# A change to a kernel

A Trainium2 kernel in raw Bass. Each change is traced through the code before it is run; then its result is given, and at the end why.

## The inputs

From the reference program:

~~~python
D_MODEL = 1024
BATCH = 1
SEQ = 256
DEPTH = 1
DEC_BATCH = 8
DEC_SEQ = 1
PAST_LEN = 1024
PAGE_SIZE = 128
D_MIX = D_MODEL
HEAD_DIM = 64
POOL_WIDTH = D_MIX // 4
POOL_WINDOWS = (2, 4, 8, 16)
POOL_GROUP = POOL_WIDTH // len(POOL_WINDOWS)
POOL_BUF = max(POOL_WINDOWS) - 1
MOBA_WIDTH = D_MIX // 2
MOBA_HEADS = MOBA_WIDTH // HEAD_DIM
MOBA_BLOCK = 256
MOBA_TOPK = 3
MOBA_Q_CHUNK = 32
MEM_WIDTH = D_MIX - POOL_WIDTH - MOBA_WIDTH
MEM_HEADS = MEM_WIDTH // HEAD_DIM
MEM_LEN = 256
ROT_DIM = HEAD_DIM // 4
ROPE_THETA = 500000.0
D_FF = 2816
RMS_EPS = 1e-6
IN_COLS = POOL_WIDTH + 3 * MOBA_WIDTH + MEM_WIDTH
kernel_name = "hymba_pool_moba_memxattn_macaron_step"
_drawn_inputs = setup_inputs
def setup_inputs(seed: int = 0) -> dict:
    key = jax.random.key(seed)
    ks = jax.random.split(key, 32)
    n_pages = PAST_LEN // PAGE_SIZE
    n_used = DEC_BATCH * n_pages
    n_phys = n_used + n_used // 4
    f32 = jnp.float32
    def nrm(k, shape, scale=1.0):
        return jax.random.normal(k, shape, f32) * scale
    def gain(k, shape):
        return 1.0 + 0.05 * jax.random.normal(k, shape, f32)
    page_table = jax.random.permutation(ks[8], n_phys)[:n_used].reshape(DEC_BATCH, n_pages).astype(jnp.int32)
    return {
        "x_prompt": nrm(ks[0], (BATCH, SEQ, D_MODEL)),
        "x_sample": nrm(ks[1], (DEC_BATCH, DEC_SEQ, D_MODEL)),
        "mem_prompt": nrm(ks[2], (BATCH, MEM_LEN, D_MODEL)),
        "cache_k": nrm(ks[3], (DEPTH, n_phys, PAGE_SIZE, MOBA_HEADS, HEAD_DIM)),
        "cache_v": nrm(ks[4], (DEPTH, n_phys, PAGE_SIZE, MOBA_HEADS, HEAD_DIM)),
        "cache_mem_k": nrm(ks[5], (DEPTH, DEC_BATCH, MEM_LEN, MEM_HEADS, HEAD_DIM)),
        "cache_mem_v": nrm(ks[6], (DEPTH, DEC_BATCH, MEM_LEN, MEM_HEADS, HEAD_DIM)),
        "state_pool": nrm(ks[7], (DEPTH, DEC_BATCH, POOL_BUF, POOL_WIDTH)),
        "page_table": page_table,
        "ffn1_norm": gain(ks[9], (DEPTH, D_MODEL)),
        "ffn1_w_in": nrm(ks[10], (DEPTH, D_MODEL, 2 * D_FF), D_MODEL ** -0.5),
        "ffn1_w_out": nrm(ks[11], (DEPTH, D_FF, D_MODEL), D_FF ** -0.5),
        "mix_norm": gain(ks[12], (DEPTH, D_MODEL)),
        "w_in": nrm(ks[13], (DEPTH, D_MODEL, IN_COLS), D_MODEL ** -0.5),
        "pool_w": nrm(ks[14], (DEPTH, len(POOL_WINDOWS), POOL_GROUP, POOL_GROUP), POOL_GROUP ** -0.5),
        "pool_scale": 1.0 + 0.1 * jax.random.normal(ks[15], (DEPTH, POOL_WIDTH), f32),
        "q_norm": gain(ks[16], (DEPTH, HEAD_DIM)),
        "k_norm": gain(ks[17], (DEPTH, HEAD_DIM)),
        "mem_norm": gain(ks[18], (DEPTH, D_MODEL)),
        "mem_w_kv": nrm(ks[19], (DEPTH, D_MODEL, 2 * MEM_WIDTH), D_MODEL ** -0.5),
        "mem_q_norm": gain(ks[20], (DEPTH, HEAD_DIM)),
        "mem_k_norm": gain(ks[21], (DEPTH, HEAD_DIM)),
        "w_out": nrm(ks[22], (DEPTH, D_MIX, D_MODEL), D_MIX ** -0.5),
        "ffn2_norm": gain(ks[23], (DEPTH, D_MODEL)),
        "ffn2_w_in": nrm(ks[24], (DEPTH, D_MODEL, 2 * D_FF), D_MODEL ** -0.5),
        "ffn2_w_out": nrm(ks[25], (DEPTH, D_FF, D_MODEL), D_FF ** -0.5),
    }
def setup_inputs(seed=0):
    import zlib
    import numpy as np
    out = dict(_drawn_inputs(seed))
    spreads = {}
    factors = {'q_norm': 8.0, 'mem_q_norm': 8.0, 'ffn2_norm': 3.218}
    for name, (base, spread) in spreads.items():
        noise = np.random.default_rng([zlib.crc32(name.encode()), seed]).standard_normal(out[name].shape)
        drawn = base * np.exp(spread * noise) if base else spread * noise
        out[name] = __import__('jax').numpy.asarray(drawn.astype(out[name].dtype))
    for name, factor in factors.items():
        out[name] = (out[name] * factor).astype(out[name].dtype)
    return out
~~~

## The kernel

This version passes the check below. Parts that the changes do not touch are left out, as marked.

~~~python
from contextlib import ExitStack
import concourse.bass as bass
from concourse import mybir
import numpy as np
F32 = mybir.dt.float32
F32R = mybir.dt.float32r
BF16 = mybir.dt.bfloat16
I32 = mybir.dt.int32
ALU = mybir.AluOpType
ACT = mybir.ActivationFunctionType
AX = mybir.AxisListType
ds = bass.ds
P = 128
D = 1024
KT = D // P
DFF = 2816
HT = DFF // P
NS = 8
NP = 256
N = NS + NP
POOL, MOBA, MEM = 256, 512, 256
HD = 64
MH, CH = MOBA // HD, MEM // HD
PAST, PAGE, BLOCK = 1024, 128, 256
PAGES = PAST // PAGE
# ... lines 26 to 33 left out
RING = 4
U_MEM = 0
U_FFN1 = U_MEM + 4
U_WIN = U_FFN1 + 3 * HT
U_MIX = U_WIN + 16
U_FFN2 = U_MIX + KT
U_END = U_FFN2 + 3 * HT
# ... lines 41 to 46 stand in the diff
KV_STREAM = ([("k", b) for b in range(NS)] + [("mk", 0)] + [("v", b) for b in range(4)] + [("mv", 0)] +
             [("v", b) for b in range(4, NS)])
KV_AT = {kb: n for n, kb in enumerate(KV_STREAM)}
GP_PAGES = 6
def shape_constants():
# ... lines 52 to 55 left out
    pos = np.concatenate([np.arange(NP), np.full(P, PAST)]).astype(np.float32).reshape(3, P)
# ... lines 57 to 82 left out
def layer(nc, a):
    ctx = ExitStack()
    with ctx:
        cursor = [1152]
        def place(name, shape, dt=F32, at=None):
            size = 4 * int(np.prod(shape[1:]))
            if at is None:
                at = cursor[0]
                cursor[0] += -(-size // 64) * 64
            return nc.alloc_sbuf_tensor_at(name, list(shape), dt, offset=at)
        def sem(name):
            return ctx.enter_context(nc.semaphore(name))
        raw = place("raw", [P, RING, 1024])
        w_hi = place("w_hi", [P, RING, 1024], F32R)
        w_lo = place("w_lo", [P, RING, 1024], F32R)
        xT = place("xT", [P, KT, N])
        x_hi = place("x_hi", [P, KT, N], F32R)
        x_lo_at = cursor[0]
        x_lo = place("x_lo", [P, KT, N], F32R)
        rows = place("rows", [32, PAST + 8], at=x_lo_at)
        probT = place("probT", [P, 2, 2 * NP], at=x_lo_at + 4160)
# ... lines 104 to 109 stand in the diff
        rstd = place("rstd", [P, N])
        rot = place("rot", [P, 4, 2, MH * HALF_ROT], at=cursor[0])
        sg = place("sg", [P, 2, N])
        p_cols = place("p_cols", [P, 2, PAGES, 32], at=cursor[0])
        h_tmp = place("h_tmp", [P, 2, N])
# ... lines 115 to 118 left out
        ones = place("ones", [P, P])
        gains = place("gains", [P, 34])
# ... lines 121 to 152 left out
        at = [region]
# ... lines 154 to 160 left out
        memT = over("memT", [P, KT, NP])
        m_hi = over("m_hi", [P, KT, NP], F32R)
        m_lo = over("m_lo", [P, KT, NP], F32R)
        g_rows = over("g_rows", [34, P])
        at[0] = region
        qp = over("qp", [P, 2, 512])
        kp = over("kp", [P, 2, 512])
        vp = over("vp", [P, 2, 512])
        up = over("up", [P, 2, 512])
# ... lines 170 to 173 left out
        qT = over("qT", [P, 4, NP])
        kT = over("kT", [P, 4, NP])
        qmT = over("qmT", [P, 2, NP])
        mkT = over("mkT", [P, 2, NP])
# ... lines 178 to 180 left out
        bank = [banks[:, i, :] for i in range(8)]
# ... lines 182 to 184 left out
        raw_loaded = [sem(f"raw_loaded{i}") for i in range(RING)]
# ... lines 186 to 188 left out
        g_turned, gains_ready = sem("g_turned"), sem("gains_ready")
        m_turned, memT_ready = sem("m_turned"), sem("memT_ready")
        x_turned, res_ready = sem("x_turned"), sem("res_ready")
        sq_ready, ss_ready, root_ready, rstd_ready = sem("sq_ready"), sem("ss_ready"), sem("root_ready"), sem("rstd_ready")
        xn_ready, xhi_ready, xlo_ready = sem("xn_ready"), sem("xhi_ready"), sem("xlo_ready")
# ... lines 194 to 196 left out
        proj_done, proj_evac = sem("proj_done"), sem("proj_evac")
        vec_step = sem("vec_step")
        var_ready, sqh_ready, sd_ready, nrm_ready = sem("var_ready"), sem("sqh_ready"), sem("sd_ready"), sem("nrm_ready")
        qb_psum, qb_ready, gp_done, k_used, v_used = sem("qb_psum"), sem("qb_ready"), sem("gp_done"), sem("k_used"), sem("v_used")
        qk_turned, qkT_ready = sem("qk_turned"), sem("qkT_ready")
# ... lines 202 to 224 left out
        def kv_wait(eng, kind, b):
            n = KV_AT[(kind, b)]
            eng.wait_ge(kv_loaded[n % KV_SLOTS], kv_level(n))
# ... lines 228 to 231 left out
        def y_rows(eng, g):
            eng.wait_ge(y_turned, g + 1)
            if g < 2:
                dst, src = kv[0:NS, 0, g * 512:(g + 1) * 512], bank[g][0:NS, :]
            else:
                dst, src = kv[:, 1, (g - 2) * 512:(g - 1) * 512], bank[g][:, :]
            if eng is act_engine[0]:
                eng.activation(dst, src, ACT.Copy).then_inc(y_ready, 1)
            else:
                eng.tensor_copy(dst, src).then_inc(y_ready, 1)
        act_engine = [None]
        TURN_BANKS = (0, 1, 2, 0, 2, 3)
        PV_ORDER = (0, 2, 1)
        PV_USED = {0: 4, 2: 5, 1: 9}
# ... lines 246 to 256 stand in the diff
            def load_unit(n0, j, i, src):
                n = n0 + j
                if not (isinstance(i, int) and n + 4 * i < RING):
                    sp.wait_ge(lo_ready, 4 * i + n - RING + 1)
                sp.dma_start(raw[:, n % RING, :].rearrange("p (k c) -> p k c", k=src.shape[1]), src)\
                    .then_inc(raw_loaded[n % RING], 16)
            def ffn_in_units(f, lo, hi):
                n0 = (U_FFN1, U_FFN2)[f]
                with sp.Fori(lo, hi) as i:
# ... lines 266 to 279 left out
            def load_kv(n):
                kind, b = KV_STREAM[n]
                if n >= KV_SLOTS:
# ... lines 283 to 285 left out
                    else:
                        sp.wait_ge(v_used, V_ORDER.index(wb if was == "v" else "mem") + 1)
# ... lines 288 to 313 left out
            for dst, name in ((rope, "rope"), (samp, "samp"), (delta, "delta"), (back, "back"), (rank, "rank"),
                              (causal, "causal"), (band, "band")):
                sp.dma_start(dst[:], a[name]).then_inc(c_loaded, 16)
            sp.dma_start(ext[NS:P, :], a["state_pool"][0].rearrange("b j c -> (b j) c")).then_inc(c_loaded, 16)
            sp.wait_ge(const_set, 1)
            for g in range(4):
                lo = HD * (g % 2)
                sp.dma_start(pool_wd[lo:lo + HD, g // 2, lo:lo + HD], a["pool_w"][0, g]).then_inc(poolw_loaded, 16)
            sp.dma_start(a["state_out"][0, :, 0:BUF - 1, :], a["state_pool"][0, :, 1:BUF, :]).then_inc(stored, 16)
            sp.wait_ge(pg_loaded, 16)
            for s, (lo, hi) in enumerate(((0, 5), (5, 8), (8, 11))):
# ... lines 325 to 333 stand in the diff
                    return
                sp.wait_ge(lo_ready, U_WIN + r - RING + 1)
                dst = raw[:, (U_WIN + r) % RING, :].rearrange("p (k c) -> p k c", k=2)
                last = POOL + 3 * MOBA
                sp.dma_start(dst[:, :, 0:256], w_in[:, 2 * j:2 * j + 2, 0:256]).then_inc(raw_loaded[(U_WIN + r) % RING], 16)
                sp.dma_start(dst[:, :, 256:512], w_in[:, 2 * j:2 * j + 2, last:last + 256])\
                    .then_inc(raw_loaded[(U_WIN + r) % RING], 16)
# ... lines 341 to 351 left out
            sp.wait_ge(nrm_ready, 7)
            sp.wait_ge(proj_evac, 12)
            sp.dma_start(a["k_out"][0, 0].rearrange("(t p) h d -> p t (h d)", p=P), kp[:]).then_inc(mid_stored, 16)
# ... lines 355 to 359 left out
            sp.dma_start(a["buf_out"][0, 0], up[P - BUF:P, 1, 0:POOL]).then_inc(mid_stored, 16)
            sp.dma_start(a["ks_out"][0, :, 0].rearrange("b h d -> b (h d)"), ks[:]).then_inc(mid_stored, 16)
            sp.dma_start(a["vs_out"][0, :, 0].rearrange("b h d -> b (h d)"), vs[:]).then_inc(mid_stored, 16)
            sp.dma_start(a["state_out"][0, :, BUF - 1, :], us[:, 0:POOL]).then_inc(mid_stored, 16)
# ... lines 364 to 374 left out
        def _(pool):
            pool.memset(pool_wd[:], 0.0).then_inc(const_set, 1)
# ... lines 377 to 382 stand in the diff
                    slot = kv_wait(pool, "k", b)
                    k_rows = kv[:, slot, 0:GP_PAGES * 512].rearrange("p (t c) -> p t c", c=512)
                    pool.tensor_tensor(k_rows, k_rows, qb[:, b % QB, :].unsqueeze(1).to_broadcast([P, GP_PAGES, 512]),
                                       ALU.mult).then_inc(gp_done, 1)
                else:
                    g = b - NS
                    slot = kv_wait(pool, "mk", 0)
# ... lines 390 to 395 stand in the diff
                n = n0 + j
                act.wait_ge(raw_loaded[n % RING], raw_level(n, i))
                if not (isinstance(i, int) and n + 4 * i < RING):
# ... lines 399 to 405 stand in the diff
                    act.activation(tmp[:, m, 0:cols], src[:, m, :], ACT.Square).then_inc(sq_ready, 1)
            def norm_root(inst, cols, bk):
# ... lines 408 to 417 stand in the diff
            def table(func, k):
                act.activation(dummy[:, k:k + 1], dummy[:, 3:4], func)
            def ffn(f):
# ... lines 421 to 425 left out
                        split(n0 + 3 + 2 * s, 0, i)
                        silu(f, i * 2 + s, s)
# ... lines 428 to 433 stand in the diff
            def head_squares(inst, buf):
                if inst:
                    act.wait_ge(var_ready, inst)
                act.activation(sq_h[0:buf.shape[0], 0:buf.shape[1], 0:buf.shape[2]], buf, ACT.Square).then_inc(sqh_ready, 1)
            def evac(nb_, tts=range(3)):
                for tt in tts:
                    if tt < 2:
                        act.wait_ge(proj_done, 2 * nb_ + tt + 1)
                    else:
                        act.wait_ge(w_used, U_WIN + 4 * nb_ + 4)
                    src = bank[3 * (nb_ % 2) + tt]
                    if tt == 0:
                        act.activation((qs, ks, vs, us)[nb_][:], src[0:NS, :], ACT.Copy).then_inc(proj_evac, 1)
                    else:
                        act.activation((qp, kp, vp, up)[nb_][:, tt - 1, :], src[:, :], ACT.Copy).then_inc(proj_evac, 1)
            def queries(b):
# ... lines 450 to 452 left out
                act.activation(qb[:, b % QB, :], bank[6][:, :], ACT.Copy).then_inc(qb_ready, 1)
# ... lines 454 to 456 left out
            for g in range(4):
                act.wait_ge(m_turned, g + 1)
                act.activation(memT[:, 2 * g:2 * g + 2, :].rearrange("p k c -> p (k c)"), bank[g][:, :], ACT.Copy)\
# ... lines 460 to 484 stand in the diff
            head_squares(0, qs[:].unsqueeze(1))
            split(U_WIN + 4)
            head_sd(0, NS, MH)
            split(U_WIN + 5)
            split(U_WIN + 6)
            queries(0)
            split(U_WIN + 7)
            evac(0, [1, 2])
            queries(1)
            act.wait_ge(proj_evac, 3)
# ... lines 495 to 503 left out
            act.wait_ge(proj_evac, 6)
# ... lines 505 to 511 left out
            split(U_WIN + 14)
            queries(5)
            split(U_WIN + 15)
# ... lines 515 to 519 left out
            head_squares(4, mem_kv[:, :, 0:256])
            head_sd(4, P, 2 * CH)
# ... lines 522 to 540 stand in the diff
                        act.activation(sg[:, pr, :], bank[4 + pr][:, 0:N], ACT.Copy).then_inc(pooled_ready, 1)
                    for pr in range(2):
                        act.wait_ge(pool_psum, pr + 1)
                        act.activation(tmp[:, pr, :], bank[4 + pr][:, 0:N], ACT.Copy, scale=gains[:, 32 + pr:33 + pr])\
                            .then_inc(pool_ready, 1)
                elif what == "HA":
# ... lines 547 to 550 left out
                    for h in range(2):
                        for t in range(2):
                            n = keys_of(k, t)
                            act.activation(prob[:, h, t, 0:n], bank[h][:, t * NP:t * NP + n], ACT.Exp, scale=SCALE,
                                           bias=nb[:, k % 2, h, t:t + 1], accum_out=sm[:, k % 2, h, t:t + 1]).then_inc(exp_done, 1)
                elif what == "HB":
                    act.wait_ge(pT_psum, k + 1)
                    if k:
# ... lines 559 to 564 stand in the diff
                    if k + 2 < NS + 4:
                        queries(k + 2)
                elif what == "SA":
# ... lines 568 to 570 left out
                    if k < 2:
                        act.activation(rows[:, 0:512], bank[4][0:32, :], ACT.Copy).then_inc(rows_ready, 1)
                        act.activation(rows[:, 512:1024], bank[(5, 6)[k]][0:32, :], ACT.Copy).then_inc(rows_ready, 1)
                        act.activation(rows[:, 1024:1025], bank[7][0:32, 256:257], ACT.Copy).then_inc(rows_ready, 1)
                    else:
                        act.activation(rows[:, 0:NP], bank[4][0:32, 0:NP], ACT.Copy).then_inc(rows_ready, 1)
# ... lines 577 to 581 left out
                elif what == "SD":
                    act.wait_ge(p_psum, k + 1)
                    if k < 2:
                        act.activation(p_cols[:, k % 2, :, :].rearrange("p t c -> p (t c)"), bank[4][:, 0:256], ACT.Copy)\
                            .then_inc(pcols_ready, 1)
                        act.activation(p_own8[:, k, :], bank[7][0:NS, 320:352], ACT.Copy).then_inc(pcols_ready, 1)
# ... lines 588 to 590 left out
                elif what == "Y":
                    act.wait_ge(v_used, PV_USED[k])
                    act.activation(y_rows_s[:], bank[5][:, :], ACT.Copy).then_inc(yr_ready, 1)
# ... lines 594 to 596 left out
            for m in range(KT):
                act.activation(x_hi[:, m, :], tmp[:, m, :], ACT.Copy).then_inc(cat_hi, 1)
            table(ACT.Sqrt, 1)
            for r in range(2, KT + 2):
# ... lines 601 to 607 stand in the diff
        @block.vector
        def _(vec):
# ... lines 610 to 614 left out
            def split(n0, j=0, i=0):
                n = n0 + j
# ... lines 617 to 637 stand in the diff
                        vec.wait_ge(out_done, (KT - 1) * inst + idx + 1)
                    else:
                        vec.wait_ge(w_used, last + 1)
                    vec.scalar_tensor_tensor(out=xT[:, m, :], in0=bank[m][:, 0:N], scalar=weight, in1=xT[:, m, :],
                                             op0=ALU.mult, op1=ALU.add).then_inc(res_ready, 1)
# ... lines 643 to 661 left out
            def heads_var(inst, nrows, nt, nh):
                vec.wait_ge(sqh_ready, inst + 1)
                if inst:
                    vec.wait_ge(sd_ready, inst)
# ... lines 666 to 669 left out
            def heads_scale(inst, buf, nt, nh, gain, rope_at):
                nrows = buf.shape[0]
                vec.wait_ge(sd_ready, inst + 1)
                chain(vec.reciprocal(rs_h[0:nrows, 0:nt * nh], sd_h[0:nrows, 0:nt * nh]))
                heads = buf.rearrange("p t (h d) -> p t h d", d=HD)
                for step in range(2):
                    for t in range(nt):
# ... lines 677 to 679 left out
                        if step and rope_at is None and t == nt - 1:
                            one.then_inc(nrm_ready, 1)
# ... lines 682 to 699 left out
                vec.tensor_tensor(x2, r[2], r[3], ALU.add).then_inc(nrm_ready, 1)
            def own_keys(hf):
# ... lines 702 to 706 left out
                vec.tensor_tensor(own_e[:], delta[:, 4 * hf:4 * hf + 4, :], own8[:].unsqueeze(1).to_broadcast([NS, 4, MH]),
                                  ALU.mult).then_inc(own_ready, 1)
            def key_logits(b):
                if b < NS:
                    slot = kv_wait(vec, "k", b)
                    vec.wait_ge(qb_ready, b + 1)
                    part = kv[:, slot, GP_PAGES * 512:PAGES * 512].rearrange("p (t c) -> p t c", c=512)
# ... lines 714 to 718 left out
                    part = kv[:, slot, 0:GP_PAGES * 512].rearrange("p (t h d) -> p t h d", d=HD, h=MH)
                    vec.tensor_reduce(logits[:, 0:GP_PAGES, b, :], part, AX.X, ALU.add).then_inc(k_used, 1)
# ... lines 721 to 729 left out
            vec.tensor_copy(gains[:], bank[4][:, 0:34]).then_inc(gains_ready, 1)
            for m in range(KT):
# ... lines 732 to 745 stand in the diff
            vec.tensor_copy(mem_kv[:, 1, :], bank[5][:, :]).then_inc(gu_free, 1)
            ffn(0)
            for r in range(2):
# ... lines 749 to 755 stand in the diff
            vec.tensor_copy(causal_b[:], causal[:]).then_inc(mask_ready, 1)
            heads_var(0, NS, 1, MH)
            split(U_WIN + 4)
            heads_scale(0, qs[:].unsqueeze(1), 1, MH, 0, 2)
            for r in range(5, 8):
                split(U_WIN + r)
            key_logits(0)
            split(U_WIN + 8)
            heads_var(1, P, 2, MH)
            split(U_WIN + 9)
# ... lines 766 to 778 left out
            split(U_WIN + 14)
            split(U_WIN + 15)
# ... lines 781 to 785 left out
            heads_scale(4, mem_kv[:, :, 0:256], 2, CH, 3, None)
            heads_var(5, NS, 1, CH)
# ... lines 788 to 794 stand in the diff
                    vec.wait_ge(sc_ready, k + 1)
                    if k < MH // 2:
                        vec.tensor_reduce(mx[:, k % 2, :, 0], banks[:, 0:2, 0:P], AX.X, ALU.max).then_inc(vec_step, 1)
                        chained[0] += 1
                        chain(vec.tensor_reduce(mx[:, k % 2, :, 1], banks[:, 0:2, NP:2 * NP], AX.X, ALU.max))
                    else:
                        chain(vec.tensor_reduce(mx[:, k % 2], banks[:, 0:2, :].rearrange("p h (t c) -> p h t c", t=2), AX.X, ALU.max))
                    vec.tensor_scalar(nb[:, k % 2], mx[:, k % 2], -SCALE, None, ALU.mult).then_inc(nb_ready, 1)
                elif what == "HB":
# ... lines 804 to 814 left out
                elif what == "SB":
# ... lines 816 to 830 left out
                    vec.tensor_scalar(stats[:, 15:16], stats[:, 14:15], -SCALE, None, ALU.mult).then_inc(smn_ready, 1)
# ... lines 832 to 844 left out
                elif what == "Y":
                    vec.wait_ge(yr_psum, PV_ORDER.index(k) + 1)
                    for two in range(2):
                        r = slice(HD * two, HD * two + HD)
                        if k < 2:
                            for b4 in range(4):
                                first = b4 * (P + MH) + two
                                some = vec.tensor_copy(tmp[r, 2:6, 4 * k + b4],
                                                       bank[5][r, first:first + 3 * 34 + 1:34])
                        else:
                            for hp in range(2):
                                first = 34 * hp + two
                                some = vec.tensor_copy(tmp[r, 6 + hp, 0:NS], bank[5][r, first:first + 7 * 68 + 1:68])
                        some.then_inc(ys_ready, 1)
            for m in range(KT):
                vec.wait_ge(cat_hi, m + 1)
                vec.tensor_tensor(x_lo[:, m, :], tmp[:, m, :], x_hi[:, m, :].bitcast(F32), ALU.subtract).then_inc(cat_lo, 1)
# ... lines 862 to 868 stand in the diff
            for g in range(0, 6, 2):
                y_rows(vec, g)
        @block.tensor
        def _(pe):
# ... lines 873 to 876 left out
            def weights(slot, c0, c1):
                return w_hi[:, slot, c0:c1], w_lo[:, slot, c0:c1]
# ... lines 879 to 900 stand in the diff
                for k in range(2):
                    outer(n0 + k, n0 + k, hidden(k), k == 0, False, f if k == 0 else None,
# ... lines 903 to 909 left out
            def outer(n, unit, x, start, stop, first_of, ready):
                pe.wait_ge(lo_ready, unit + 1)
                ready()
                for idx, m in enumerate(M_ORDER):
                    if first_of is not None and m == 0:
                        pe.wait_ge(gu_free, 2 + HT * (first_of + 1))
                    mm = three(bank[m][:, 0:N], weights(n % RING, m * P, (m + 1) * P), x, start, stop)
                    if stop and idx < KT - 1:
                        mm.then_inc(out_done, 1)
                mm.then_inc(w_used, 1)
            def project(nb_, j, tts=range(3)):
                r = 4 * nb_ + j
                if j == 0 and nb_ >= 2:
                    pe.wait_ge(proj_evac, 3 * (nb_ - 1))
                pe.wait_ge(lo_ready, U_WIN + r + 1)
# ... lines 925 to 937 stand in the diff
                    pe.wait_ge(qb_ready, b)
                if b < NS:
# ... lines 940 to 949 left out
            turn(bank[4][:, 0:34], g_rows[:], 34).then_inc(g_turned, 1)
# ... lines 951 to 957 left out
            for m in range(KT):
                bk = X_BANKS[m]
                if bk < 4:
                    pe.wait_ge(memT_ready, bk + 1)
                if bk == 4:
                    pe.wait_ge(gains_ready, 1)
                turn(bank[bk][:, 0:NS], x_rows[0:NS, 0, m * P:(m + 1) * P], NS)
                for t in range(2):
                    mm = turn(bank[bk][:, NS + t * P:NS + (t + 1) * P], x_rows[:, 1 + t, m * P:(m + 1) * P])
                mm.then_inc(x_turned, 1)
# ... lines 968 to 989 stand in the diff
            for j in range(4):
                project(0, j, [1, 2])
# ... lines 992 to 994 left out
            for nb_ in range(1, 4):
                for j in range(4):
# ... lines 997 to 1021 stand in the diff
                    for g in range(4):
                        out, r = bank[4 + g // 2], slice(HD * (g % 2), HD * (g % 2) + HD)
                        u0, u1 = (up[:, t, g * HD:(g + 1) * HD] for t in range(2))
                        pe.matmul(out[r, NS:NS + P], u0, band[:, g, 0:P], start=True, stop=True)
                        pe.matmul(out[r, NS + P:N], u1, band[:, g, P + EDGE:], start=True, stop=False)
# ... lines 1027 to 1031 left out
                    for pr in range(2):
                        pe.wait_ge(pooled_ready, pr + 1)
                        pe.matmul(bank[4 + pr][:, 0:N], pool_wd[:, pr, :], sg[:, pr, :], start=True, stop=True).then_inc(pool_psum, 1)
                elif what == "HA":
                    if k in (0, MH // 2):
                        pe.wait_ge(qkT_ready, 4 if k == 0 else 6)
# ... lines 1038 to 1043 left out
                    for t in range(2):
# ... lines 1045 to 1049 left out
                        if masked:
                            c0 = t * (NP + P)
# ... lines 1052 to 1054 left out
                elif what == "HB":
# ... lines 1056 to 1059 left out
                    else:
                        pe.wait_ge(qkT_ready, 6)
# ... lines 1062 to 1118 left out
                elif what == "V":
                    if k == 0:
                        pe.wait_ge(rows_ready, 3)
                    if k == "mem":
# ... lines 1123 to 1125 left out
                        for b2 in range(4):
                            for t in range(2):
                                for two in range(2):
                                    for hp in range(2):
                                        part = 32 * (2 * two + hp)
                                        c0 = (2 * b2 + two) * 512 + t * 256 + hp * P
                                        mm = pe.matmul(bank[5][part:part + 32, b2 * P:(b2 + 1) * P], pm_cols[:, t, :],
                                                       kv[:, slot, c0:c0 + P], start=(t == 0), stop=(t == 1))
                    else:
                        half, b4 = k // 4, k % 4
                        pe.wait_ge(pcols_ready, 2 * half + 2)
# ... lines 1137 to 1139 left out
                        for t in range(PAGES + 1):
                            for hp in range(4):
                                out = bank[5][32 * hp:32 * hp + 32, b4 * P:(b4 + 1) * P]
                                if t < PAGES:
                                    c0 = t * 512 + hp * P
# ... lines 1145 to 1158 left out
            pe.wait_ge(res_ready, 4 * KT)
# ... lines 1160 to 1187 left out
~~~

## The check

Each version is built for the chip and then run in the instruction-level simulator with its race detector on. The run must end, and the outputs must be finite and agree with the reference within bounds. A version can fail by a data race, a semaphore race, a deadlock, NaN or inf, wrong values, a read of memory that it has not written, or a refusal by the build. The simulator fills memory that was never written with NaN and refuses most reads of bytes that still belong to an earlier tile.

## Change 1, to the kernel above

~~~diff
--- before.py
+++ after.py
@@ -41,6 +41,7 @@
 LEAD = 2
 X_BANKS = (5, 6, 7, 0, 1, 2, 3, 4)
 M_ORDER = (4, 5, 6, 7, 0, 1, 2, 3)
+J_ORDER = (2, 3, 0, 1)
 KV_SLOTS = 4
 QB = 3
 HELD = 6
@@ -104,6 +105,7 @@
         band = place("band", [P, 4, 2 * P + EDGE])
         tmp = place("tmp", [P, KT, N])
         mem_kv = place("mem_kv", [P, 2, 512])
+        m_tmp = place("m_tmp", [P, KT, NP], at=cursor[0] + 4 * 3 * PAGES * 512)
         kv = place("kv", [P, KV_SLOTS, PAGES * 512])
         y_rows_s = place("y_rows_s", [P, 512], at=cursor[0])
         root = place("root", [P, N])
@@ -246,11 +248,18 @@
         def keys_of(pair, t):
             return P if pair < MH // 2 and t == 0 else NP
         def steps(eng):
-            yield from [("XQ", 0), ("L", 6), ("HA", 0), ("POOL", 0), ("XM", 0), ("SA", 0), ("L", 7), ("SB", 0), ("SC", 0),
-                        ("HA", 1), ("HB", 0), ("L", 8), ("SD", 0), ("L", 9), ("V", 0), ("HA", 2), ("L", 10), ("L", 11),
-                        ("HB", 1), ("V", 1), ("SA", 1), ("SB", 1), ("HA", 3), ("SC", 1), ("HB", 2), ("V", 2), ("SD", 1),
-                        ("SA", 2), ("SB", 2), ("HA", 4), ("SC", 2), ("HB", 3), ("V", 3), ("Y", 0), ("SD", 2), ("HA", 5),
-                        ("HB", 4), ("V", "mem"), ("Y", 2), ("HB", 5), ("V", 4), ("V", 5), ("V", 6), ("V", 7), ("Y", 1)]
+            for what, k in [("L", 6), ("R", 0), ("POOL", 0), ("XM", 0), ("SA", 0), ("L", 7), ("SB", 0), ("L", 8), ("SC", 0),
+                            ("L", 9), ("R", 1), ("L", 10), ("L", 11), ("SD", 0), ("V", 0), ("R", 2), ("V", 1), ("SA", 1),
+                            ("SB", 1), ("R", 3), ("SC", 1), ("V", 2), ("SD", 1), ("SA", 2), ("SB", 2), ("R", 4), ("SC", 2),
+                            ("V", 3), ("Y", 0), ("SD", 2), ("R", 5), ("V", "mem"), ("Y", 2), ("R", 6), ("V", 4), ("V", 5),
+                            ("V", 6), ("V", 7), ("Y", 1)]:
+                if what != "R":
+                    yield what, k
+                    continue
+                for part in {"tensor": ("HA", "HB"), "vector": ("HB", "HA"), "scalar": ("HB", "HA", "HX")}[eng]:
+                    p = k if part == "HA" else k - 1
+                    if 0 <= p < 6:
+                        yield part, p
         block = ctx.enter_context(nc.Block())
         @block.sync
         def _(sp):
@@ -325,9 +334,10 @@
                 ffn_in_units(0, lo, hi)
                 load_kv(s)
             ffn_out_units(0)
+            sp.wait_ge(xlo_ready, KT)
             load_kv(3)
             def load_projection(r):
-                j = r % 4
+                j = J_ORDER[r % 4]
                 if r < 12:
                     c0 = POOL + MOBA * (r // 4)
                     load_unit(U_WIN, r, 0, w_in[:, 2 * j:2 * j + 2, c0:c0 + 512])
@@ -377,6 +387,14 @@
             pool.memset(ones[:], 1.0).then_inc(const_set, 1)
             pool.memset(eps_col[:], EPS).then_inc(const_set, 1)
             pool.memset(dummy[:], 1.0).then_inc(const_set, 1)
+            def norm_lo(inst, src, hi, lo, cols, order):
+                for idx, m in enumerate(order):
+                    pool.wait_ge(xhi_ready, KT * inst + idx + 1)
+                    pool.tensor_tensor(lo[:, m, :], src[:, m, 0:cols], hi[:, m, :].bitcast(F32), ALU.subtract)\
+                        .then_inc(xlo_ready, 1)
+            norm_lo(0, m_tmp, m_hi, m_lo, NP, range(KT))
+            norm_lo(1, tmp, x_hi, x_lo, N, range(KT))
+            norm_lo(2, tmp, x_hi, x_lo, N, M_ORDER)
             for b in range(NS + 4):
                 pool.wait_ge(qb_ready, b + 1)
                 if b < NS:
@@ -390,6 +408,7 @@
                     m_keys = kv[:, slot, g * 1024:(g + 1) * 1024].rearrange("p (b t c) -> p b t c", b=2, t=2)
                     q_two = qb[:, b % QB, :].rearrange("p (b c) -> p b c", b=2).unsqueeze(2).to_broadcast([P, 2, 2, 256])
                     pool.tensor_tensor(m_keys, m_keys, q_two, ALU.mult).then_inc(gp_done, 1)
+            norm_lo(3, tmp, x_hi, x_lo, N, M_ORDER)
         @block.scalar
         def _(act):
             def split(n0, j=0, i=0):
@@ -399,7 +418,7 @@
                     act.wait_ge(w_used, 4 * i + n - RING + 1)
                 act.activation(w_hi[:, n % RING, :], raw[:, n % RING, :], ACT.Copy).then_inc(hi_ready, 1)
             def norm_squares(inst, src, cols, order, ready, base):
-                if inst:
+                if inst > 1:
                     act.wait_ge(xlo_ready, KT * inst)
                 for idx, m in enumerate(order):
                     act.wait_ge(ready, base + idx + 1)
@@ -408,10 +427,10 @@
                 act.wait_ge(ss_ready, inst + 1)
                 act.activation(root[:, 0:cols], bank[bk][:, 0:cols], ACT.Sqrt, bias=eps_col[:, 0:1],
                                scale=1.0 / D).then_inc(root_ready, 1)
-            def norm_hi(inst, dst, cols, order):
+            def norm_hi(inst, dst, src, cols, order):
                 for idx, m in enumerate(order):
                     act.wait_ge(xn_ready, KT * inst + idx + 1)
-                    act.activation(dst[:, m, :], tmp[:, m, 0:cols], ACT.Copy).then_inc(xhi_ready, 1)
+                    act.activation(dst[:, m, :], src[:, m, 0:cols], ACT.Copy).then_inc(xhi_ready, 1)
             def silu(f, c, s):
                 act.wait_ge(w_used, (U_FFN1, U_FFN2)[f] + 2 * c + 2)
                 act.activation(sg[:, s, :], bank[2 * s][:, 0:N], ACT.Silu).then_inc(silu_ready, 1)
@@ -428,6 +447,13 @@
                 with act.Fori(0, 5) as i:
                     for j in range(4):
                         split(n0 + 2 * HT + LEAD, j, i)
+            def turned(groups):
+                for g in groups:
+                    dst = (qT, qT, kT, kT, qmT, mkT)[g]
+                    act.wait_ge(qk_turned, g + 1)
+                    half = 2 * (g % 2) if g < 4 else 0
+                    act.activation(dst[:, half:half + 2, :].rearrange("p k c -> p (k c)"), bank[TURN_BANKS[g]][:, :],
+                                   ACT.Copy).then_inc(qkT_ready, 1)
             def head_sd(inst, nrows, width):
                 act.wait_ge(var_ready, inst + 1)
                 act.activation(sd_h[0:nrows, 0:width], var_h[0:nrows, 0:width], ACT.Sqrt).then_inc(sd_ready, 1)
@@ -460,25 +486,24 @@
                     .then_inc(memT_ready, 1)
             for k in range(KT):
                 act.wait_ge(memT_ready, k // 2 + 1)
-                act.activation(tmp[:, k, 0:NP], memT[:, k, :], ACT.Square).then_inc(sq_ready, 1)
+                act.activation(m_tmp[:, k, :], memT[:, k, :], ACT.Square).then_inc(sq_ready, 1)
             split(0)
+            norm_root(0, NP, 6)
+            norm_hi(0, m_hi, m_tmp, NP, range(KT))
             split(1)
-            norm_root(0, NP, 6)
-            norm_hi(0, m_hi, NP, range(KT))
+            norm_squares(1, xT, N, range(KT), res_ready, 0)
             split(2)
-            split(3)
-            norm_squares(1, xT, N, range(KT), res_ready, 0)
             norm_root(1, N, 7)
-            norm_hi(1, x_hi, N, range(KT))
-            split(4)
-            split(5)
+            norm_hi(1, x_hi, tmp, N, range(KT))
+            for r in range(3, 6):
+                split(r)
             ffn(0)
             table(ACT.Sqrt, 1)
             for r in range(3):
                 split(U_WIN + r)
             norm_squares(2, xT, N, M_ORDER, res_ready, KT)
             norm_root(2, N, 4)
-            norm_hi(2, x_hi, N, M_ORDER)
+            norm_hi(2, x_hi, tmp, N, M_ORDER)
             split(U_WIN + 3)
             evac(0, [0])
             act.wait_ge(proj_evac, 1)
@@ -522,19 +547,15 @@
             evac(3)
             act.wait_ge(proj_evac, 12)
             head_squares(5, us[:, 256:512].unsqueeze(1))
+            turned(range(4))
             act.activation(ext[0:NS, :], us[:, 0:POOL], ACT.Copy).then_inc(ext_ready, 1)
             head_sd(5, NS, CH)
             head_squares(6, up[:, :, 256:512])
             head_sd(6, P, 2 * CH)
             table(ACT.Exp, 2)
-            for what, k in steps(act):
-                if what in ("XQ", "XM"):
-                    for g in range(4) if what == "XQ" else (4, 5):
-                        dst = (qT, qT, kT, kT, qmT, mkT)[g]
-                        act.wait_ge(qk_turned, g + 1)
-                        half = 2 * (g % 2) if g < 4 else 0
-                        act.activation(dst[:, half:half + 2, :].rearrange("p k c -> p (k c)"), bank[TURN_BANKS[g]][:, :],
-                                       ACT.Copy).then_inc(qkT_ready, 1)
+            for what, k in steps("scalar"):
+                if what == "XM":
+                    turned((4, 5))
                 elif what == "POOL":
                     for pr in range(2):
                         act.wait_ge(pooled_psum, pr + 1)
@@ -559,6 +580,7 @@
                         act.wait_ge(pv_done, k)
                     n = 3 * P if k < MH // 2 else 4 * P
                     act.activation(probT[:, :, 0:n], banks[:, 2:4, 0:n], ACT.Copy).then_inc(probT_ready, 1)
+                elif what == "HX":
                     act.wait_ge(pv_done, k + 1)
                     act.activation(tmp[:, 2 + k, NS:N], bank[7][:, 0:NP], ACT.Copy).then_inc(head_ready, 1)
                 elif what == "L":
@@ -601,7 +623,7 @@
                 split(U_MIX + r)
             norm_squares(3, xT, N, M_ORDER, res_ready, 2 * KT)
             norm_root(3, N, 4)
-            norm_hi(3, x_hi, N, M_ORDER)
+            norm_hi(3, x_hi, tmp, N, M_ORDER)
             ffn(1)
             for g in range(1, 6, 2):
                 y_rows(act, g)
@@ -617,21 +639,13 @@
                 vec.wait_ge(hi_ready, 4 * i + n + 1)
                 vec.tensor_tensor(w_lo[:, n % RING, :], raw[:, n % RING, :], w_hi[:, n % RING, :].bitcast(F32),
                                   ALU.subtract).then_inc(lo_ready, 1)
-            def norm(inst, src, g0, hi, lo, cols, order):
+            def norm(inst, src, g0, dst, cols, order):
                 vec.wait_ge(root_ready, inst + 1)
                 vec.reciprocal(rstd[:, 0:cols], root[:, 0:cols]).then_inc(rstd_ready, 1)
                 vec.wait_ge(rstd_ready, inst + 1)
-                order = list(order)
-                for idx in range(KT + 1):
-                    if idx < KT:
-                        m = order[idx]
-                        vec.scalar_tensor_tensor(out=tmp[:, m, 0:cols], in0=src[:, m, :], scalar=gains[:, g0 + m:g0 + m + 1],
-                                                 in1=rstd[:, 0:cols], op0=ALU.mult, op1=ALU.mult).then_inc(xn_ready, 1)
-                    if idx >= 1:
-                        m = order[idx - 1]
-                        vec.wait_ge(xhi_ready, KT * inst + idx)
-                        vec.tensor_tensor(lo[:, m, :], tmp[:, m, 0:cols], hi[:, m, :].bitcast(F32), ALU.subtract)\
-                            .then_inc(xlo_ready, 1)
+                for m in order:
+                    vec.scalar_tensor_tensor(out=dst[:, m, 0:cols], in0=src[:, m, :], scalar=gains[:, g0 + m:g0 + m + 1],
+                                             in1=rstd[:, 0:cols], op0=ALU.mult, op1=ALU.mult).then_inc(xn_ready, 1)
             def residual(inst, last, weight):
                 for idx, m in enumerate(M_ORDER):
                     if idx < KT - 1:
@@ -732,14 +746,14 @@
                 vec.wait_ge(x_turned, m + 1)
                 vec.tensor_copy(xT[:, m, :], bank[X_BANKS[m]][:, 0:N]).then_inc(res_ready, 1)
             split(0)
+            vec.wait_ge(gains_ready, 1)
+            norm(0, memT, 16, m_tmp, NP, range(KT))
             split(1)
-            vec.wait_ge(gains_ready, 1)
-            norm(0, memT, 16, m_hi, m_lo, NP, range(KT))
             split(2)
-            split(3)
-            norm(1, xT, 0, x_hi, x_lo, N, range(KT))
-            split(4)
-            split(5)
+            vec.wait_ge(xhi_ready, KT)
+            norm(1, xT, 0, tmp, N, range(KT))
+            for r in range(3, 6):
+                split(r)
             vec.wait_ge(kvm_done, 1)
             vec.tensor_copy(mem_kv[:, 0, :], bank[4][:, :]).then_inc(gu_free, 1)
             vec.wait_ge(w_used, 4)
@@ -749,7 +763,7 @@
                 split(U_WIN + r)
             residual(0, U_WIN - 1, 0.5)
             split(U_WIN + 2)
-            norm(2, xT, 8, x_hi, x_lo, N, M_ORDER)
+            norm(2, xT, 8, tmp, N, M_ORDER)
             split(U_WIN + 3)
             vec.wait_ge(c_loaded, 16 * 12)
             vec.tensor_copy(ident_b[:], ident[:]).then_inc(mask_ready, 1)
@@ -788,7 +802,7 @@
             heads_scale(5, us[:, 256:512].unsqueeze(1), 1, CH, 2, None)
             heads_var(6, P, 2, CH)
             heads_scale(6, up[:, :, 256:512], 2, CH, 2, None)
-            for what, k in steps(vec):
+            for what, k in steps("vector"):
                 if what == "L":
                     key_logits(k)
                 elif what == "HA":
@@ -862,7 +876,7 @@
             for r in range(2, KT + 2):
                 split(U_MIX + r)
             residual(1, U_FFN2 - 1, 1.0)
-            norm(3, xT, 24, x_hi, x_lo, N, M_ORDER)
+            norm(3, xT, 24, tmp, N, M_ORDER)
             vec.wait_ge(mid_stored, 16 * MID_STORES)
             ffn(1)
             residual(2, U_END - 1, 0.5)
@@ -879,22 +893,24 @@
             def sum_squares(inst, cols, order, bk):
                 for idx, m in enumerate(order):
                     pe.wait_ge(sq_ready, KT * inst + idx + 1)
-                    mm = pe.matmul(bank[bk][:, 0:cols], ones[:], tmp[:, m, 0:cols], start=(idx == 0), stop=(idx == KT - 1))
+                    mm = pe.matmul(bank[bk][:, 0:cols], ones[:], (tmp if inst else m_tmp)[:, m, 0:cols], start=(idx == 0), stop=(idx == KT - 1))
                 mm.then_inc(ss_ready, 1)
             def turn(out, in_, k=P):
                 return pe.transpose(out, in_, ident[0:k, 0:k])
             def ffn(f):
                 n0, inst = (U_FFN1, U_FFN2)[f], (1, 3)[f]
-                pe.wait_ge(xlo_ready, KT * (inst + 1))
+                order = list((range(KT), M_ORDER)[f])
                 with pe.Fori(0, HT // 2) as i:
                     for s in range(2):
                         pe.wait_ge(gu_free, i * 2 + (s + HT * f + 1))
                         for half in range(2):
                             j = 2 * s + half
                             pe.wait_ge(lo_ready, i * 4 + (n0 + j + 1))
-                            for k in range(KT):
+                            for idx, k in enumerate(order):
+                                if j == 0:
+                                    pe.wait_ge(xlo_ready, KT * inst + idx + 1)
                                 mm = three(bank[j][:, 0:N], weights((n0 + j) % RING, k * P, (k + 1) * P),
-                                           (x_hi[:, k, :], x_lo[:, k, :]), k == 0, k == KT - 1)
+                                           (x_hi[:, k, :], x_lo[:, k, :]), idx == 0, idx == KT - 1)
                             mm.then_inc(w_used, 1)
                 n0 += 2 * HT
                 hidden = lambda k: tuple(h[:, ds(k, 1), :].rearrange("p a n -> p (a n)") for h in (h_hi, h_lo))
@@ -925,13 +941,32 @@
                 for tt in tts:
                     c0 = (0, NS, NS + P)[tt]
                     for kk in range(2):
-                        k = 2 * j + kk
+                        k = 2 * J_ORDER[j] + kk
+                        if nb_ == 0 and tt == 0:
+                            pe.wait_ge(xlo_ready, 2 * KT + 2 * j + kk + 1)
                         mm = three(bank[3 * (nb_ % 2) + tt][:, :], (x_hi[:, k, c0:c0 + P], x_lo[:, k, c0:c0 + P]),
-                                   weights((U_WIN + r) % RING, kk * 512, kk * 512 + 512), k == 0, k == KT - 1)
+                                   weights((U_WIN + r) % RING, kk * 512, kk * 512 + 512), j + kk == 0, j + kk == 4)
                     if j == 3 and tt < 2:
                         mm.then_inc(proj_done, 1)
                 if 2 in tts:
                     mm.then_inc(w_used, 1)
+            def turns(groups):
+                pe.wait_ge(nrm_ready, 4 if groups[0] == 0 else 7)
+                for g in groups:
+                    if g == 0:
+                        pe.wait_ge(proj_evac, 9)
+                    if g == 3:
+                        pe.wait_ge(qkT_ready, 1)
+                    if g == 4:
+                        pe.wait_ge(qkT_ready, 3)
+                    if g == 5:
+                        pe.wait_ge(proj_evac, 12)
+                    src, c0 = ((qp, 0), (qp, 256), (kp, 0), (kp, 256), (up, 256), (mem_kv, 0))[g]
+                    for hh in range(2):
+                        for t in range(2):
+                            mm = turn(bank[TURN_BANKS[g]][:, hh * NP + t * P:hh * NP + (t + 1) * P],
+                                      src[:, t, c0 + hh * P:c0 + (hh + 1) * P])
+                    mm.then_inc(qk_turned, 1)
             def queries(b):
                 pe.wait_ge(nrm_ready, 1 if b < NS else 6)
                 if b:
@@ -968,22 +1003,22 @@
             pe.wait_ge(const_set, 4)
             pe.wait_ge(res_ready, KT)
             sum_squares(0, NP, range(KT), 6)
-            pe.wait_ge(xlo_ready, KT)
             for j in range(4):
                 pe.wait_ge(lo_ready, j + 1)
                 for t in range(2):
                     for kk in range(2):
                         k = 2 * j + kk
+                        if t == 0:
+                            pe.wait_ge(xlo_ready, k + 1)
                         mm = three(bank[4 + t][:, :], (m_hi[:, k, t * P:(t + 1) * P], m_lo[:, k, t * P:(t + 1) * P]),
                                    weights(j, kk * 512, kk * 512 + 512), k == 0, k == KT - 1)
                     if j == 3 and t == 0:
                         mm.then_inc(kvm_done, 1)
                 mm.then_inc(w_used, 1)
-                if j == 1:
+                if j == 0:
                     sum_squares(1, N, range(KT), 7)
             ffn(0)
             sum_squares(2, N, M_ORDER, 4)
-            pe.wait_ge(xlo_ready, 3 * KT)
             pe.wait_ge(c_loaded, 16 * 12)
             for j in range(4):
                 project(0, j, [0])
@@ -997,25 +1032,11 @@
                     project(nb_, j)
                     if j in (0, 2):
                         queries(2 * nb_ + j // 2)
+            turns((0, 1, 2, 3))
             pairs_done = own_turned = own_back = 0
-            for what, k in steps(pe):
-                if what in ("XQ", "XM"):
-                    pe.wait_ge(nrm_ready, 4 if what == "XQ" else 7)
-                    if what == "XQ":
-                        pe.wait_ge(proj_evac, 9)
-                    for g in range(4) if what == "XQ" else (4, 5):
-                        src, c0 = ((qp, 0), (qp, 256), (kp, 0), (kp, 256), (up, 256), (mem_kv, 0))[g]
-                        if g == 3:
-                            pe.wait_ge(qkT_ready, 1)
-                        if g == 5:
-                            pe.wait_ge(proj_evac, 12)
-                        if g == 4:
-                            pe.wait_ge(qkT_ready, 3)
-                        for hh in range(2):
-                            for t in range(2):
-                                mm = turn(bank[TURN_BANKS[g]][:, hh * NP + t * P:hh * NP + (t + 1) * P],
-                                          src[:, t, c0 + hh * P:c0 + (hh + 1) * P])
-                        mm.then_inc(qk_turned, 1)
+            for what, k in steps("tensor"):
+                if what == "XM":
+                    turns((4, 5))
                 elif what == "POOL":
                     pe.wait_ge(proj_evac, 12)
                     pe.wait_ge(ext_ready, 1)
~~~

### Trace

**Step 1. The hunks.**
- `J_ORDER = (2, 3, 0, 1)` is new.
- `m_tmp` [P, 8, 256] is placed at the base of `kv` plus 49152 bytes.
- `steps` is rewritten. Each "R" expands per engine into HA(k), HB(k-1) and, on scalar only, HX(k-1).
- Sync: `xlo_ready >= KT` is awaited before `load_kv(3)`, and projection slices follow `J_ORDER`.
- Pool: `norm_lo` 0, 1, 2 run before the key loop and 3 runs after it.
- Scalar: the memory squares go to `m_tmp`, the guard becomes `inst > 1`, splits are reordered, `turned` is factored out, and HX is split from HB.
- Vector: `norm` only scales, and there is a new `xhi_ready >= KT` wait.
- Tensor: `xlo_ready` waits become per slice, `project` gets new flags, `turns` is factored out, and `sum_squares(1)` follows j == 0.

**Step 2. `m_tmp` bytes.** `kv` rows are 4 slots of 16384 bytes, so +49152 is slot 3, and 8192 bytes fit in it. Its accesses are:
- ACT squares write it.
- PE `sum_squares(0)` reads it.
- Vector `norm(0)` writes it after `root_ready` 1, which follows `ss_ready` 1.
- ACT `norm_hi(0)` reads it after `xn_ready`.
- Pool reads it after `xhi_ready`.

Can the slot 3 load hit it? `sp.wait_ge(xlo_ready, KT)` is reached only after all eight Pool reads, and those follow every other reader. Slots 0 to 2 are other bytes. Where `x_rows` lies is left out.

**Step 3. `tmp` with the guard removed for inst 1.** `norm_squares(1)` is now the first writer of `tmp`. `norm(1)` overwrites it after `root_ready` 2, which follows PE's reads. `norm_squares(2)` waits for `xlo_ready` 16, so Pool has read it. `norm_squares(3)` waits for 24, and its `res_ready` waits follow the mixing matmuls. The first head or pooled write to `tmp` comes after projections whose matmuls waited for `xlo_ready` up to 24. `root` and `rstd`: `norm_hi(0)` has seen `xn_ready` 8 before ACT writes `root` again, and Vector's `xhi_ready >= KT` wait covers `rstd`.

**Step 4. Does the start-up deadlock?**
- ACT: squares 0, split 0, root 0, hi 0, split 1, squares 1, split 2, root 1, hi 1, splits 3 to 5.
- Vector: split 0, norm 0, splits 1 and 2, norm 1, splits 3 to 5.
- PE: sums 0; j=0 needs `lo_ready` 1 and `xlo_ready` 1 and 2; sums 1 needs `sq_ready` 16; j=1 needs `lo_ready` 2; j=3 needs `lo_ready` 4.

Root 1 needs only sums 1, which follows j=0. Vector split 3 follows norm 1, which needs root 1. ACT split 4 waits for `w_used` 1 and split 5 for 2, given by j=0 and j=1. No cycle appears.

**Step 5. Banks in that phase.** Sums 0 use bank 6, sums 1 bank 7, and the memory projection banks 4 and 5. `res_ready >= KT` has all x turns copied out. Sums 1 run between j=0 and j=1 of open groups in 4 and 5. A start flag clears bits only in its own bank, so the open groups survive.

**Step 6. `norm_lo` counts.** Instances 0 to 3 wait on `KT*inst+idx+1`, and only Pool now increments `xlo_ready`. The orders are range, range, M_ORDER, M_ORDER, which match `norm_hi`. In `ffn`, inst is 1 or 3: the waits are 9 to 16, or 25 to 32, in the same order. Inside the Fori these are fixed thresholds on a rising count, so later trips pass. Banks j=1 to 3 follow j=0 on PE. Operands are SBUF fp32 and an F32R output, with no PSUM operand on Pool. The key loop needs `qb_ready`, which comes after norm 2, and instance 3 comes after step L 11's work. Pool's order does not block.

**Step 7. Overwrites of `x_hi` and `x_lo`.** Instance 2 follows `sum_squares(2)`, which PE issues after `ffn(0)` and which waits for residual results. Instance 3 follows residual 1, so the readers of `rows`, `probT` and the mixing copy in those bytes are past. `m_lo` is read by PE before `ffn(0)` starts its groups.

**Step 8. `project`.** k = 2*J_ORDER[j]+kk gives 4,5,6,7,0,1,2,3, which is M_ORDER. The waits are 17 to 24. Start is j+kk==0, only at (0,0). Is stop at `j + kk == 4` wrong? (3,1) gives 4, (3,0) and (2,1) give 3, so stop falls on the last only. Loads use the same j both below r=12 and in the u slice after it. Ring slots still use `U_WIN + r`. Tiles 1 and 2 of block 0 run after all of tile 0, whose waits covered every slice.

**Step 9. Turns moved earlier.** PE `turns((0,1,2,3))` waits for `nrm_ready` 4 and `proj_evac` 9, freeing banks 0 to 2. Group 3 reuses bank 0 after `qkT_ready` 1. ACT reaches `turned(range(4))` after `evac(3)` and `head_squares(5)`. Neither needs the turns, since PE issued block 3 first. Groups 4 and 5 keep `nrm_ready` 7, `qkT_ready` 3 and `proj_evac` 12. HB still waits for `qkT_ready` 6 before using banks 2 and 3.

**Step 10. The pair pipeline.**
- R 0: HA 0 everywhere.
- R 1: PE HA 1, HB 0; Vector HB 0, HA 1; ACT HB 0, HA 1, HX 0.
- R 3: PE HA 3, HB 2; ACT HB 2, HA 3, HX 2.
- R 6: HB 5 and HX 5 only.

PE's HA k needs the banks freed by exp k-1, done in R k-1. Vector HB k-1 needs the same exp. ACT HA k needs `nb_ready` k+1, which Vector gives after PE's HA k. HX k-1 waits for `pv_done` k, which needs ACT's own HB copy, issued earlier. No cycle. `prob` is rewritten by HA k after ACT HB k-1 waited for `pT_psum` k.

**Step 11. Bank 7.** Can PE's next PV write meet HX's read? PV of pair k needs `probT_ready` k+1, and ACT gives that in HB k, after HX k-1. ScalarE is strict FIFO, and the count needs completion of a later instruction. SD 0 reads bank 7 after HX 0's wait, and PE's V 0 waits for `pcols_ready` 2 before R 2. New is SC 1 directly after HX 2 on ACT: SD 1's transposes on PE appear to need the exponentials ACT makes there, but those lines are left out. SA 1 after HB 1 and V 1 keeps its old PE neighbours, and its wait is also left out.

**Step 12. Decode order.** L 8 to L 11 come earlier. Queries 10 need Vector L 7, and queries 11 need L 8, both issued earlier without later ACT work. Bank 6 is taken by SA 1 only after L 11. `sg` is last read in POOL before SD 0 writes `p_cols` over it.

**Step 13. Weighing.** No printed line fails. The riskiest new access is `m_tmp` inside `kv` slot 3, closed by `sp.wait_ge(xlo_ready, KT)`. The remaining doubt is bank 7 around SC 1 and SA 1, where waits are unseen; a race there would be the failure. The forecast is a pass.

Verdict before the run: it passes the check (chance of passing: 80 in 100).

### Result

The version passed the check.

## Why change 1 passed

A near version read memory that it had not written, or went out of bounds:

~~~text
RuntimeError: Attempt to read data for sbuf tensor tmp_58 (id: 15) accessed memory that's uninitialized
~~~

From that version to this one:

~~~diff
--- before.py
+++ after.py
@@ -419,5 +419,5 @@
                 act.activation(w_hi[:, n % RING, :], raw[:, n % RING, :], ACT.Copy).then_inc(hi_ready, 1)
             def norm_squares(inst, src, cols, order, ready, base):
-                if inst:
+                if inst > 1:
                     act.wait_ge(xlo_ready, KT * inst)
                 for idx, m in enumerate(order):
@@ -894,5 +894,5 @@
                 for idx, m in enumerate(order):
                     pe.wait_ge(sq_ready, KT * inst + idx + 1)
-                    mm = pe.matmul(bank[bk][:, 0:cols], ones[:], tmp[:, m, 0:cols], start=(idx == 0), stop=(idx == KT - 1))
+                    mm = pe.matmul(bank[bk][:, 0:cols], ones[:], (tmp if inst else m_tmp)[:, m, 0:cols], start=(idx == 0), stop=(idx == KT - 1))
                 mm.then_inc(ss_ready, 1)
             def turn(out, in_, k=P):
~~~

The case is decided by a rule in the check: no read of bytes never written. The fragile place is the move of the memory norm from `tmp` to `m_tmp`. Scalar now writes the squares with `act.activation(m_tmp[:, k, :], memT[:, k, :], ACT.Square)`, so PE must read that same buffer. It does through `(tmp if inst else m_tmp)[:, m, 0:cols]`.

The near version kept `tmp[:, m, 0:cols]`. Its `sq_ready` waits were met by writes to other bytes. The first write to `tmp` is `norm_squares(1, ...)`, which Scalar issues after `norm_root(0, NP, 6)`. That call waits for `ss_ready` 1, which PE raises only after `sum_squares(0)`. So `tmp` was unwritten at that read on every schedule, and the message names `tmp_58`.

The other differing line, `if inst > 1`, drops a wait that protected `tmp` while both norms shared it. Now `sum_squares(0)` and `norm_lo(0)` read `m_tmp`, so the first use of `tmp` needs no wait. With `if inst`, the wait for `xlo_ready` 8 would be met by `norm_lo(0)`, so it would delay and not block.

`m_tmp` lies in `kv` slot 3, bytes 49152 to 57343 from the base. `sp.wait_ge(xlo_ready, KT)` before `load_kv(3)` keeps the page load behind Pool's last read.

The trace in hindsight. The forecast was right. Steps 2 and 3 decided it: step 2 has "PE `sum_squares(0)` reads it" for `m_tmp`, and step 3 has `norm_squares(1)` as the first writer of `tmp`. Together they cover the near version's fault, though the changed operand was not quoted. Recounted: 3 times 16384 is 49152; the `xlo_ready` ranges are 1 to 8, 9 to 16, 17 to 24 and 25 to 32; `j + kk` reaches 4 only at (3,1). One statement is false: step 12 has `p_cols` written over `sg`. `p_cols` is placed at `cursor[0]` after `sg` has advanced it, so it shares its bytes with `h_tmp`; it is `rot` that shares bytes with `sg`. The verdict does not rest on it, since `ffn(0)`, the only user of `h_tmp` before the step list, is long past when SD 0 writes `p_cols`. Steps 2, 11 and 12 rest partly on left-out lines: the place of `x_rows`, the SC 1 and SA 1 waits, and the `qb` reuse waits. The pass settles the bank 7 doubt for the simulator only; on the chip it is not run.

To carry over. When a change moves one instance of a shared helper to a new scratch buffer, check every reader of that instance on every engine, because a semaphore wait can be met by a write to the new buffer while the read still names the old one.
